# A change to a kernel

A Trainium2 kernel in raw Bass. Each change is traced through the code before it is run; then its result is given, and at the end why.

## The inputs

From the reference program:

~~~python
D_MODEL = 1024
BATCH = 1
SEQ = 512
DEPTH = 2
DEC_BATCH = 8
DEC_SEQ = 4
PAST_LEN = 4096
PAGE_SIZE = 128
D_MIX = 2 * D_MODEL
D_CONV = D_MIX // 2
D_SSD = D_MIX - D_CONV
SSD_HEAD_DIM = 64
SSD_HEADS = D_SSD // SSD_HEAD_DIM
SSD_GROUPS = 2
SSD_HEADS_PER_GROUP = SSD_HEADS // SSD_GROUPS
SSD_STATE = 128
SSD_CONV = 4
SSD_CHUNK = 128
SHORT_CONV = 3
D_XBC = D_SSD + 2 * SSD_GROUPS * SSD_STATE
D_IN_PROJ = 3 * D_CONV + D_SSD + D_XBC + SSD_HEADS
D_FF = 2816
N_EXPERTS = 8
TOP_K = 2
D_FF_EXPERT = D_FF // TOP_K
N_DENSE = (DEPTH + 1) // 2
N_MOE = DEPTH // 2
EPS = 1e-6
kernel_name = 'hymba_style_shortconv_ssd_hybrid_step'
~~~

The reference program's inputs, by name, type and shape:

~~~text
x_prompt: float32 [1, 512, 1024]
x_sample: float32 [8, 4, 1024]
c_prompt: float32 [1, 1024]
c_sample: float32 [8, 1024]
state_conva: float32 [2, 8, 2, 1024]
state_convb: float32 [2, 8, 3, 1536]
state_ssm: float32 [2, 8, 16, 64, 128]
ada_w: float32 [2, 1024, 6144]
ada_b: float32 [2, 6144]
norm_pre_mix: float32 [2, 1024]
norm_post_mix: float32 [2, 1024]
norm_pre_ffn: float32 [2, 1024]
norm_post_ffn: float32 [2, 1024]
w_in: float32 [2, 1024, 5648]
w_out: float32 [2, 2048, 1024]
conva_w: float32 [2, 3, 1024]
convb_w: float32 [2, 4, 1536]
convb_b: float32 [2, 1536]
dt_bias: float32 [2, 16]
a_log: float32 [2, 16]
d_skip: float32 [2, 16]
ssd_norm: float32 [2, 1024]
ffd_w_gate: float32 [1, 1024, 2816]
ffd_w_up: float32 [1, 1024, 2816]
ffd_w_down: float32 [1, 2816, 1024]
moe_router: float32 [1, 1024, 8]
moe_w_gate: float32 [1, 8, 1024, 1408]
moe_w_up: float32 [1, 8, 1024, 1408]
moe_w_down: float32 [1, 8, 1408, 1024]
~~~

## The kernel

This version passes the check below. Parts that the changes do not touch are left out, as marked.

~~~python
from contextlib import ExitStack
import numpy as np
import concourse.bass as bass
from concourse import mybir
ALU = mybir.AluOpType
ACT = mybir.ActivationFunctionType
F32 = mybir.dt.float32
F32R = mybir.dt.float32r
AX_X = mybir.AxisListType.X
P = 128
D = 1024
KT = D // P
SEQ = 512
NB, TS = 8, 4
NS = NB * TS
T = SEQ + NS
HALF = T // 2
DEPTH = 2
HEADS, HD, NST = 16, 64, 128
GROUPS = 2
GH = HEADS // GROUPS
GT = KT // GROUPS
CH = 128
NCH = SEQ // CH
XBC = 12
FT = 11
NE = 8
NEXP = (2, NE)
SLAB = KT * P
SLABMAX = FT * P
# ... lines 31 to 36 stand in the diff
        out[name] = (at, at + n)
        at += n
# ... lines 39 to 46 stand in the diff
LAYER_PAIRS = [(N_XBC + N_MIX + 2 * KT) // 2 + n * EP for n in NEXP]
class Tally:
    def __init__(self, sem, engine):
        self.sem, self.engine, self.base, self.n = sem, engine, 0, 0
    def step(self, ins):
        ins.then_inc(self.sem, 1)
        self.n += 1
    def settle(self):
        self.engine.wait_ge(self.sem, self.base + self.n)
    def enter(self, i, each):
        outer = (self.base, self.n, each)
        self.base, self.n = self.base + self.n + i * each, 0
        return outer
    def leave(self, outer, times):
# ... lines 61 to 67 stand in the diff
    with ExitStack() as ctx:
        def sb(name, shape, dt=F32, where=ctx):
            return where.enter_context(nc.sbuf_tensor(name, shape, dt))
        def sem(name):
            return ctx.enter_context(nc.semaphore(name))
        raw = sb("raw", [P, 2, SLABMAX])
        whi = sb("whi", [P, 2, SLABMAX], F32R)
        wlo = sb("wlo", [P, 2, SLABMAX], F32R)
# ... lines 76 to 82 stand in the diff
        usb = sb("usb", [P, XBC, NB, 3 + TS])
# ... lines 84 to 90 stand in the diff
            mix = sb("mix", [P, XBC + KT, T], F32, mixer)
            usa = sb("usa", [P, KT, NB, 2 + TS], F32, mixer)
        with ExitStack() as experts:
            hid_hi = sb("hid_hi", [P, FT, T], F32R, experts)
            hid_lo = sb("hid_lo", [P, FT, T], F32R, experts)
            f = sb("f", [P, KT, T], F32, experts)
        ps = ctx.enter_context(nc.psum_tensor("ps", [P, 8, 512], F32))
        def con(name):
            a, b = CONST[name]
            return cst[:, a:b]
        def prm(layer, name):
            a, b = PACK[name]
            return par[:, layer, a:b]
# ... lines 104 to 110 left out
        def halves(v):
            return v.rearrange("p (a b) -> p a b", a=2)
        def seqs(v):
# ... lines 114 to 120 stand in the diff
        B0, C0 = KT, KT + GROUPS
        E = view(xreg, 0, GH, CH)
        Ce = view(xreg, 1024, GH, CH)
        S = view(xreg, 2048, GROUPS, GH * HD)
# ... lines 125 to 131 left out
        diag = view(wreg, 1280, 5, P)
# ... lines 133 to 149 left out
        cum = view(wreg, 5923, 5, HEADS)
# ... lines 151 to 153 left out
        dA_s = view(wreg, 6275, NB, HEADS)
# ... lines 155 to 157 left out
        sp_x = view(wreg, 4131, 5, HEADS)
# ... lines 159 to 175 left out
        PRIME = 2
        params_in, x_in = sem("params_in"), sem("x_in")
# ... lines 178 to 182 left out
        ada_landed = [sem("ada_landed0"), sem("ada_landed1")]
        ada_used = sem("ada_used")
        ada_out = sem("ada_out")
        cond_ready = sem("cond_ready")
        sq_ready, stat_done, rstd_ready = sem("sq_ready"), sem("stat_done"), sem("rstd_ready")
        smp_ready, t_ready, hhi_ready, h_ready = sem("smp_ready"), sem("t_ready"), sem("hhi_ready"), sem("h_ready")
        x_ready = sem("x_ready")
        act_steps, dve_steps = sem("act_steps"), sem("dve_steps")
        dt_done, dt_x, dt_e, dA_ready = sem("dt_done"), sem("dt_x"), sem("dt_e"), sem("dA_ready")
# ... lines 192 to 206 left out
        logits_done, router_x, router_e, comb_ready = (sem("logits_done"), sem("router_x"), sem("router_e"),
# ... lines 208 to 210 left out
        FIRST, USES = [], []
        pair = 0
        for L in range(DEPTH):
# ... lines 214 to 216 left out
        PAIRS = pair
        def bank(s):
            return ps[:, 2 * s:2 * s + 2, 0:HALF]
# ... lines 220 to 227 stand in the diff
        block = ctx.enter_context(nc.Block())
        @block.sync
        def _(sp):
# ... lines 231 to 236 stand in the diff
                    sp.wait_ge(lo_split, m * 2 + s + 1)
                    sp.dma_start(raw[:, s, 0:cols], src(s)).then_inc(raw_landed[s], 16)
            for L in range(DEPTH):
                first = FIRST[L]
                with sp.Fori(0, N_XBC // 2) as i:
                    load_pair(i + first["xbc"], lambda s: w_xbc[L, i * 2 + s], SLAB)
                with sp.Fori(0, N_MIX // 2) as i:
# ... lines 244 to 246 left out
                with sp.Fori(0, NEXP[L]) as e:
                    with sp.Fori(0, FT) as j:
                        load_pair(e * EP + j + first["exp"], lambda s: w_gu[L][e, j * 2 + s], SLAB)
                    with sp.Fori(0, N_DOWN // 2) as j:
                        load_pair(e * EP + j + (FT + first["exp"]), lambda s: w_dn[L][e, j * 2 + s], SLABMAX)
            sp.wait_ge(x_ready, DEPTH * 2 * KT)
            sp.dma_start(yT, xreg[:, :]).then_inc(y_out, 16)
# ... lines 254 to 265 stand in the diff
                    pool.dma_start(x_spill, xreg[:, :]).then_inc(spill_out, 16)
                pool.dma_start(usb[:, :, :, 0:3], s_convb[L].rearrange("p (k b t) -> p k b t", k=XBC, b=NB)
# ... lines 268 to 273 stand in the diff
                pool.wait_ge(xbc_ready, XBC * (L + 1) + 1)
                pool.wait_ge(dA_ready, L + 1)
                with pool.Fori(0, KT) as i:
                    pool.wait_ge(chunk_pe, i + (KT * L + 1))
                    for j in range(GT):
# ... lines 279 to 287 stand in the diff
                    for g in range(GROUPS):
                        pool.wait_ge(seq_new, i * 2 + (g + 1 + 2 * NB * L))
                        pool.dma_start(o_ss[L, i, g], S0[:, g, :]).then_inc(seq_out[g], 16)
# ... lines 291 to 296 stand in the diff
                pool.dma_start(o_as[L].rearrange("p (k b t) -> p k b t", k=KT, b=NB), usa[:, :, :, TS:TS + 2]
                               ).then_inc(windows_out, 16)
                pool.dma_start(o_bs[L].rearrange("p (k b t) -> p k b t", k=XBC, b=NB), usb[:, :, :, TS:TS + 3]
                               ).then_inc(windows_out, 16)
                pool.dma_start(o_ap[L], nap.rearrange("p k t -> p (k t)")).then_inc(windows_out, 16)
                pool.dma_start(o_bp[L], nbp.rearrange("p k t -> p (k t)")).then_inc(windows_out, 16)
                pool.wait_ge(stat_done, NORMS * L + GATE + 2)
# ... lines 304 to 313 stand in the diff
            def hi(m, s, cols):
                act.wait_ge(raw_landed[s], m * 16 + 16)
                act.wait_ge(slabs_used, m * 2 + (s + 1))
                nc.scalar.copy(whi[:, s, 0:cols], raw[:, s, 0:cols]).then_inc(hi_split, 1)
            def used(m, s):
                act.wait_ge(slabs_used, m * 2 + (s + 1 + PRIME))
            def make_rstd(idx, n, to):
# ... lines 321 to 323 left out
                nc.scalar.activation(to, to, ACT.Exp, scale=-0.5).then_inc(rstd_ready, 1)
            def modulate(L, nth, shift):
                act.wait_ge(smp_ready, 2 * L + nth + 1)
                nc.scalar.copy(h_hi[:, :, SEQ:T], smp).then_inc(hhi_ready, 1)
                base = (2 * L + nth) * KT
                outer = None
                with act.Fori(0, KT) as k:
                    outer = st.enter(k, 1)
                    act.wait_ge(t_ready, k + (base + 1))
                    st.step(nc.scalar.activation(sq[:, k, 0:SEQ], sq[:, k, 0:SEQ], ACT.Identity,
                                                 scale=coef[:, k, 0:1], bias=mod[:, L, k + shift, 0:1]))
# ... lines 335 to 341 stand in the diff
            act.wait_ge(x_in, 16)
            for L in range(DEPTH):
                first = FIRST[L]
# ... lines 345 to 391 left out
                act.wait_ge(taken[1], first["outA"] + 1)
# ... lines 393 to 400 left out
                with act.Fori(0, KT // 2) as i:
                    for s in range(2):
# ... lines 403 to 406 left out
                        nc.scalar.copy(h_hi[:, i * 2 + s, :], yb_t[s]).then_inc(ybhi_ready, 1)
                for g in range(GROUPS):
                    act.wait_ge(seq_in[g], 16 * (NB + 1) * (L + 1))
                act.wait_ge(windows_out, 64 * (L + 1))
                act.wait_ge(yb_ready, KT * (L + 1))
                with act.Fori(0, KT // 2) as i:
                    for s in range(2):
                        used(i + first["outB"], s)
                        hi(i + (first["outB"] + 1), s, SLAB)
                        act.wait_ge(taken[s], i + (first["outB"] + 2))
# ... lines 417 to 426 left out
                def expert(e, last):
                    m0 = e * EP + first["exp"]
# ... lines 429 to 455 left out
                for k in range(KT):
                    act.wait_ge(taken[k % 2], first["exp"] + EP * NEXP[L] - (N_DOWN // 2) + k // 2 + 2)
# ... lines 458 to 460 left out
        def _(dve):
# ... lines 462 to 467 left out
            def used(m, s):
                dve.wait_ge(slabs_used, m * 2 + (s + 1 + PRIME))
            def link(ins):
                st.step(ins)
                st.settle()
# ... lines 473 to 485 left out
            def modulate(L, nth, idx, gain, shift, scale):
# ... lines 487 to 489 left out
                dve.wait_ge(rstd_ready, NORMS * L + idx + 1)
                times_rstd_samples(x)
                v.tensor_tensor(by_seq(smp), by_seq(smp), over(mod[:, L, shift * KT:(shift + 1) * KT, 1:NM], TS),
                                ALU.add).then_inc(smp_ready, 1)
# ... lines 494 to 502 left out
            def residual(L, idx, gain, gate, src, old):
                coefficients(L, gain, gate, False)
                dve.wait_ge(rstd_ready, NORMS * L + idx + 1)
                times_rstd_samples(src)
                link(v.tensor_tensor(x[:, :, SEQ:T], smp, old[:, :, SEQ:T], ALU.add))
                with dve.Fori(0, KT) as k:
                    outer = st.enter(k, 1)
                    link(v.tensor_tensor(sq[:, k, 0:SEQ], src[:, k, 0:SEQ], rstd[:, 0:SEQ], ALU.mult))
                    v.scalar_tensor_tensor(x[:, k, 0:SEQ], sq[:, k, 0:SEQ], coef[:, k, 0:1], old[:, k, 0:SEQ],
                                           ALU.mult, ALU.add).then_inc(x_ready, 1)
                st.leave(outer, KT)
            def convolve(weights, taps, i, windows, tails, bias, before):
# ... lines 515 to 520 left out
                for j in range(taps):
# ... lines 522 to 526 left out
                    else:
# ... lines 528 to 531 left out
                        if j < taps - 1:
                            st.step(last)
                last.then_inc(conv_done, 1)
            dve.sem_inc(lo_split, PRIME)
            dve.sem_inc(taken[0], 1)
            dve.sem_inc(taken[1], 1)
            dve.sem_inc(conv_done, 1)
            dve.sem_inc(xbc_ready, 1)
# ... lines 540 to 569 stand in the diff
                dve.wait_ge(dt_x, 2 * L + 2)
                link(v.tensor_scalar(sp_r, sp_t, -1.0, None, ALU.add))
# ... lines 572 to 579 left out
                v.tensor_tensor(dA_s[0:NS], dA[0:NS, NCH:NCH + 1, :].broadcast_to([NS, NB, HEADS]),
                                over(con("in_seq")[0:NS], HEADS), ALU.mult).then_inc(dA_ready, 1)
                dve.wait_ge(windows_in, 32 * (L + 1))
                with dve.Fori(0, N_XBC // 2) as i:
                    outer = st.enter(i, 2 * 9)
                    for s in range(2):
                        t = i * 2 + s
                        dve.wait_ge(taken[s], i + (first["xbc"] + 2))
# ... lines 588 to 595 left out
                st.step(v.tensor_copy(cum[:, 0:NCH, :], ps[:, 7, 0:64].rearrange("p (c h) -> p c h", c=NCH)))
                link(v.tensor_copy(cum[0:NS, NCH, :], ps[0:NS, 7, 128:144]))
                st.step(v.tensor_tensor(wend[:, 0:NCH, :], ps[:, 7, 64:128].rearrange("p (c h) -> p c h", c=NCH),
                                        cum[:, 0:NCH, :], ALU.subtract))
                v.tensor_tensor(wend[0:NS, NCH, :], ps[0:NS, 7, 144:160], cum[0:NS, NCH, :], ALU.subtract
# ... lines 601 to 606 stand in the diff
                                        con("tri_seq")[0:NS].unsqueeze(1).broadcast_to([NS, GROUPS, NS]), ALU.mult))
                xT_s = ps[0:NS, 4:6, :].rearrange("p a (h d) -> p (a h) d", d=HD)
                st.step(v.tensor_tensor(xdt_s[0:NS].rearrange("p (h d) -> p h d", h=HEADS), xT_s,
                                        over(dt_t[0:NS, NCH, :], HD), ALU.mult))
                st.step(v.tensor_tensor(xe_s[0:NS].rearrange("p (h d) -> p h d", h=HEADS), xT_s,
                                        over(wend[0:NS, NCH, :], HD), ALU.mult))
# ... lines 613 to 623 left out
                with dve.Fori(0, KT) as i:
                    outer = st.enter(i, 7 + 7 + 2 + 2 + 3)
                    c, h0 = i // 2, (i % 2) * GH
                    mA, mB = i * 2 + first["mix"], i * 2 + (first["mix"] + 1)
                    lo(mB, 0, SLAB)
                    dve.wait_ge(chunk_pe, i + (KT * L + 2))
                    st.step(v.tensor_scalar(Bm[0:NS], Bt_s[0:NS], con("in_seq")[0:NS, bass.ds(i, 1)], None, ALU.mult))
# ... lines 631 to 638 stand in the diff
                                            over(dt_t[:, c, bass.ds(h0, GH)], HD), ALU.mult))
                    st.step(v.tensor_tensor(xe.rearrange("p (h d) -> p h d", h=GH), xT_c,
                                            over(wend[:, c, bass.ds(h0, GH)], HD), ALU.mult))
                    link(v.tensor_tensor(E, ps[:, 4:6, :].rearrange("p a (h t) -> p (a h) t", h=4),
                                         over(cum[:, c, bass.ds(h0, GH)], CH), ALU.subtract))
                    v.tensor_scalar(E, E, 0.0, None, ALU.min).then_inc(chunk_seg, 1)
                    dve.wait_ge(chunk_act, i * 2 + (2 + 2 * KT * L))
                    v.tensor_tensor(E, E, cbm.unsqueeze(1).broadcast_to([P, GH, CH]), ALU.mult).then_inc(chunk_G, 1)
# ... lines 647 to 664 left out
                    for g in range(GROUPS):
                        v.tensor_tensor(S0[:, g, :], S0[:, g, :], ps[:, 4 + g, :], ALU.add).then_inc(seq_new, 1)
# ... lines 667 to 669 left out
                    for j in range(GT):
                        y = mix[:, (i % 2) * GT + j, bass.ds(c * CH, CH)]
                        ins = v.scalar_tensor_tensor(y, y, prm(L, "d_skip")[:, bass.ds((i % 2) * GT + j, 1)],
# ... lines 673 to 675 left out
                    ins.then_inc(units_free, 1)
# ... lines 677 to 680 left out
                st.step(v.tensor_tensor(yt[0:HD], yo_s[0:HD], ec[0:HD, :, 0, :], ALU.mult))
                st.step(v.tensor_tensor(yt[HD:P], yo_s[HD:P], ec[HD:P, :, 1, :], ALU.mult))
                link(v.tensor_tensor(xs[:, :, SEQ:T], xs[:, :, SEQ:T], over(prm(L, "d_skip"), NS), ALU.mult))
                link(v.tensor_tensor(yt, yt, yd_s, ALU.add))
                link(v.tensor_tensor(xs[:, :, SEQ:T], xs[:, :, SEQ:T], yt, ALU.add))
                with dve.Fori(0, KT) as k:
# ... lines 687 to 692 stand in the diff
                        for s in range(2):
                            k = i * 2 + s + GT * g
                            v.scalar_tensor_tensor(yb_t[s], mix[:, k, :], prm(L, "ssd_norm")[:, bass.ds(k, 1)], rg[g],
                                                   ALU.mult, ALU.mult).then_inc(ybf_ready, 1)
                            dve.wait_ge(ybhi_ready, k + (KT * L + 1))
                            v.tensor_tensor(h_lo[:, k, :], yb_t[s], h_hi[:, k, :].bitcast(F32), ALU.subtract
                                            ).then_inc(yb_ready, 1)
                            lo(i + (first["outA"] + 1 + GT // 2 * g), s, SLAB)
                for s in range(2):
                    dve.wait_ge(taken[s], first["outB"] + 1)
                with dve.Fori(0, KT // 2) as i:
                    for s in range(2):
                        used(i + first["outB"], s)
# ... lines 706 to 716 stand in the diff
                    dve.wait_ge(logits_done, 1)
                    st.step(v.tensor_copy(pr[:, 0:NCH, :], ps[:, 7, 0:32].rearrange("p (c e) -> p c e", c=NCH)))
                    link(v.tensor_copy(pr[0:NS, NCH, :], ps[0:NS, 7, 32:40]))
                    link(v.tensor_reduce(pm, pr, axis=AX_X, op=ALU.max))
                    v.tensor_tensor(pr, pr, over(pm, NE), ALU.subtract).then_inc(router_x, 1)
# ... lines 722 to 726 left out
                    with dve.Fori(0, NCH + 1) as c:
                        outer = st.enter(c, 5)
# ... lines 729 to 733 left out
                        link(v.tensor_tensor(cmp, cmp, cmq, ALU.add))
                        link(v.tensor_reduce(rank[:, c, :], cmp, axis=AX_X, op=ALU.add))
                    st.leave(outer, NCH + 1)
                    link(v.tensor_scalar(rank, rank, 2.0, None, ALU.is_lt))
                    link(v.tensor_tensor(comb[:, :, :], rank, pr, ALU.mult))
# ... lines 739 to 747 stand in the diff
                    tiles = (e + sum(NEXP[:L])) * FT
                    def gate_up(j, cols):
                        m = m0 + j
# ... lines 751 to 754 left out
                        lo(m + 1, 0, cols)
                        used(m, 1)
# ... lines 757 to 764 stand in the diff
                    if L:
                        v.tensor_tensor(diag, ident.unsqueeze(1).broadcast_to([P, 5, P]),
                                        comb[:, :, bass.ds(e, 1)].broadcast_to([P, 5, P]), ALU.mult
                                        ).then_inc(diag_ready, 1)
                    with dve.Fori(0, FT - 1) as j:
                        outer = st.enter(j, 1 if L else 0)
                        gate_up(j, SLAB)
                    st.leave(outer, FT - 1)
                    gate_up(FT - 1, SLABMAX)
                    def down(j, cols):
                        for s in range(2):
                            dve.wait_ge(hid_ready, tiles + (FT + 1))
                            used(m0 + FT + j, s)
                            f_k = halves(f[:, j * 2 + s, :])
# ... lines 779 to 793 stand in the diff
            def slab(m, s, kt, a_hi, a_lo):
                pe.wait_ge(lo_split, m * 2 + (s + 1 + PRIME))
                pe.wait_ge(taken[s], m + 1)
                n = 0
                for k in range(kt):
                    for w, a in ((whi, a_hi), (whi, a_lo), (wlo, a_hi)):
                        for half in range(2):
                            ins = mm(ps[:, 2 * s + half, 0:HALF], w[:, s, k * P:(k + 1) * P],
# ... lines 802 to 816 stand in the diff
                    pe.wait_ge(sq_ready, 5 * KT * L + base + n + 1)
                    for half in range(2):
                        ins = mm(to[:, half, :], ones, src(k)[:, half * HALF:(half + 1) * HALF], start=(n == 0),
                                 stop=(n == len(ks) - 1))
                ins.then_inc(stat_done, 1)
            def by_token(to, n, weights):
                for c in range(NCH + 1):
                    rows = CH if c < NCH else NS
                    for part in range(2):
                        h = (h_hi, h_lo)[part]
                        for k in range(KT):
                            ins = mm(to[0:rows, n * c:n * (c + 1)], h[:, k, c * CH:c * CH + rows].bitcast(F32),
                                     weights[:, n * k:n * (k + 1)], start=(part + k == 0),
                                     stop=(part == 1 and k == KT - 1))
                return ins
            pe.sem_inc(slabs_used, PRIME)
# ... lines 833 to 845 stand in the diff
                pe.wait_ge(dA_ready, L + 1)
                dA_p = dA[:, 0:NCH, :].rearrange("p c h -> p (c h)")
                mm(ps[:, 7, 0:64], tri, dA_p, start=True, stop=True)
# ... lines 849 to 858 stand in the diff
                    nc.tensor.transpose(ps[0:NS, 6, g * P:(g + 1) * P], mix[:, B0 + g, SEQ:T], ident)
                for g in range(GROUPS):
                    mm(ps[0:NS, 6, 256 + NS * g:256 + NS * (g + 1)], mix[:, B0 + g, SEQ:T], mix[:, C0 + g, SEQ:T],
                       start=True, stop=True)
                for h in range(HEADS):
                    ins = mm(ps[:, 7, NS * h:NS * (h + 1)], dA[0:NS, NCH, h:h + 1].to_broadcast([NS, P]),
                             con("tri_seq")[0:NS], start=True, stop=True)
                ins.then_inc(smp_pe, 1)
                pe.wait_ge(smp_G, L + 1)
                for h in range(HEADS):
                    a = HD * (h % 2)
                    ins = mm(ps[a:a + HD, 6, (h // 2) * NS:(h // 2 + 1) * NS], xdt_s[0:NS, h * HD:(h + 1) * HD],
                             E_s[0:NS, h, :], start=True, stop=True)
                ins.then_inc(smp_y, 1)
                if L == 0:
                    pe.sem_inc(chunk_pe, 1)
                with pe.Fori(0, NCH) as c:
                    for g in range(GROUPS):
# ... lines 877 to 881 left out
                        for j in range(GT):
                            nc.tensor.transpose(ps[:, 6, j * P:(j + 1) * P], x_st[j], ident)
                        nc.tensor.transpose(ps[:, 7, 0:NST], B_st, ident)
                        for gg in range(GROUPS):
                            pe.wait_ge(seq_in[gg], i * 16 + (16 + 16 * (NB + 1) * L))
# ... lines 887 to 895 stand in the diff
                                     dA_st[:, h:h + 1].to_broadcast([P, P]), tri, start=True, stop=True)
                        ins.then_inc(chunk_pe, 1)
                        slab(mA, 1, KT, h_hi, h_lo)
                        slab(mB, 0, KT, h_hi, h_lo)
                        pe.wait_ge(chunk_G, i + (KT * L + 1))
                        pe.wait_ge(chunk_Ce, i + (KT * L + 1))
                        for h in range(GH):
                            a = HD * (h % 2)
                            to = ps[a:a + HD, 7, (h // 2) * CH:(h // 2 + 1) * CH]
                            mm(to, xdt[:, h * HD:(h + 1) * HD], E[:, h, :], start=True, stop=False)
                            mm(to, S[:, g, h * HD:(h + 1) * HD], Ce[:, h, :], start=False, stop=True)
                        mm(ps[:, 6, :], Bt, xe, start=True, stop=True).then_inc(chunk_y, 1)
                        for gg in range(GROUPS):
                            ins = mm(ps[:, 4 + gg, :], Bm[0:NS, gg * NST:(gg + 1) * NST],
                                     xe_s[0:NS, gg * GH * HD:(gg + 1) * GH * HD], start=True, stop=True)
                        ins.then_inc(seq_pe, 1)
                        slab(mB, 1, KT, h_hi, h_lo)
# ... lines 913 to 919 stand in the diff
                        slab(i + first["outA"], s, KT, ya_hi, ya_lo)
                pe.wait_ge(yb_ready, KT * (L + 1))
                with pe.Fori(0, KT // 2) as i:
# ... lines 923 to 959 stand in the diff
    a = {k: np.asarray(v) for k, v in inputs.items()}
    def tiles(w):
        *lead, k, n = w.shape
        w = w.reshape(*lead, k // P, P, n // P, P)
        d = len(lead)
        return np.ascontiguousarray(np.moveaxis(w, (d + 2, d + 1, d, d + 3), (d, d + 1, d + 2, d + 3))).reshape(
            *lead, n // P, P, k)
    def by_feature(v):
# ... lines 968 to 974 stand in the diff
        cols = [by_feature(a["ada_b"][L]), by_feature(a["norm_pre_mix"][L]), by_feature(a["norm_post_mix"][L]),
                by_feature(a["norm_pre_ffn"][L]), by_feature(a["norm_post_ffn"][L]),
                np.moveaxis(by_feature(a["conva_w"][L]), 2, 1), np.moveaxis(by_feature(a["convb_w"][L]), 2, 1),
# ... lines 978 to 990 stand in the diff
    c = KT
    ff = a["ffd_w_gate"].shape[-1] // 2
    def gate_up(wg, wu):
        g, u = tiles(wg), tiles(wu)
        return np.stack([g, u], 2).reshape(g.shape[0], -1, P, D)
    def states(v):
        v = v.reshape(DEPTH, NB, v.shape[2], -1, P)
        return np.ascontiguousarray(v.transpose(0, 4, 3, 1, 2)).reshape(DEPTH, P, -1)
    split = a["ffd_w_gate"][0].reshape(D, 2, ff).transpose(1, 0, 2)
    splitu = a["ffd_w_up"][0].reshape(D, 2, ff).transpose(1, 0, 2)
    w_out = tiles(a["w_out"]).reshape(DEPTH, KT, P, 2, D).transpose(0, 3, 1, 2, 4)
    arrays = {
        "xT": by_feature(xall).reshape(P, -1),
# ... lines 1004 to 1013 stand in the diff
        "w_out": w_out.reshape(DEPTH, 2 * KT, P, D),
        "w_gu0": gate_up(split, splitu),
        "w_dn0": tiles(a["ffd_w_down"][0].reshape(2, ff, D)),
        "w_gu1": gate_up(a["moe_w_gate"][0], a["moe_w_up"][0]),
        "w_dn1": tiles(a["moe_w_down"][0]),
# ... lines 1019 to 1029 left out
    def rows(v, n, tile):
# ... lines 1031 to 1038 left out
~~~

## The check

Each version is built for the chip and then run in the instruction-level simulator with its race detector on. The run must end, and the outputs must be finite and agree with the reference within bounds. A version can fail by a data race, a semaphore race, a deadlock, NaN or inf, wrong values, a read of memory that it has not written, or a refusal by the build. The simulator fills memory that was never written with NaN and refuses most reads of bytes that still belong to an earlier tile.

## Change 1, to the kernel above

~~~diff
--- before.py
+++ after.py
@@ -31,6 +31,9 @@
 EPS = 1e-6
 MODS = 6 * KT
 NM = 1 + NB
+NG = 2 * MODS // 4
+MOD_AT = {(0, "pre_mix"): (4, 5), (0, "cum"): (6,), (0, "gate"): (7,), (0, "post_mix"): (8, 9), (0, "pre_ffn"): (10, 11),
+          (0, "post_ffn"): (20, 21), (1, "pre_mix"): (22, 23)}
 def columns(*fields):
     at, out = 0, {}
     for name, n in fields:
@@ -39,8 +42,8 @@
     return out, at
 PACK, NPACK = columns(("ada_b", MODS), ("pre_mix", KT), ("post_mix", KT), ("pre_ffn", KT), ("post_ffn", KT),
                       ("conva", 3 * KT), ("convb", 4 * XBC), ("convb_b", XBC), ("ssd_norm", KT), ("d_skip", KT),
-                      ("w_dt", KT * HEADS), ("dt_bias", HEADS), ("a_log", HEADS), ("router", KT * NE))
-CONST, NCONST = columns(("tri", P), ("ident", P), ("ones", P), ("tri_seq", NS), ("same_seq", NS), ("in_seq", NB),
+                      ("w_dt", KT * HEADS), ("dt_bias", HEADS), ("a_log", HEADS))
+CONST, NCONST = columns(("tri", P), ("ident", P), ("ones", 1), ("tri_seq", NS), ("same_seq", NS), ("in_seq", NB),
                         ("eps", 1), ("before", NE * NE))
 N_XBC, N_MIX, N_GU, N_DOWN = XBC, 4 * KT, 2 * FT, KT
 EP = (N_GU + N_DOWN) // 2
@@ -61,7 +64,7 @@
         base, n, each = outer
         assert self.n == each, (self.n, each)
         self.base, self.n = base, n + times * each
-def hybrid_decoder(nc, xT, cT, pack, const, s_conva, s_convb, s_ssm, w_ada, w_xbc, w_mix, w_out, w_gu0, w_dn0, w_gu1,
+def hybrid_decoder(nc, xT, cT, pack, const, w_router, s_conva, s_convb, s_ssm, w_ada, w_xbc, w_mix, w_out, w_gu0, w_dn0, w_gu1,
                    w_dn1, yT, o_ap, o_bp, o_sp, o_as, o_bs, o_ss):
     x_spill = nc.dram_tensor("x_spill", [P, KT * T], F32).ap()
     w_gu, w_dn = (w_gu0, w_gu1), (w_dn0, w_dn1)
@@ -76,7 +79,9 @@
         adaw = sb("adaw", [P, 2, SLAB])
         cst = sb("cst", [P, NCONST])
         par = sb("par", [P, DEPTH, NPACK])
-        cond = sb("cond", [P, KT, NM])
+        cond = sb("cond", [P, KT, 32])
+        modT = sb("modT", [P, 4, 32])
+        router = sb("router", [P, KT * NE])
         mod = sb("mod", [P, DEPTH, MODS, NM])
         coef = sb("coef", [P, KT, NM])
         comb = sb("comb", [P, 5, NE])
@@ -84,7 +89,7 @@
         h_hi = sb("h_hi", [P, KT, T], F32R)
         h_lo = sb("h_lo", [P, KT, T], F32R)
         xreg = sb("xreg", [P, KT * T])
-        wreg = sb("wreg", [P, 6560])
+        wreg = sb("wreg", [P, 6480])
         with ExitStack() as mixer:
             ya_hi = sb("ya_hi", [P, KT, T], F32R, mixer)
             ya_lo = sb("ya_lo", [P, KT, T], F32R, mixer)
@@ -114,7 +119,7 @@
             return v.rearrange("p (b t) -> p b t", b=NB)
         def over(v, n):
             return v.unsqueeze(len(v.shape)).broadcast_to([*v.shape, n])
-        ident, tri, ones = con("ident"), con("tri"), con("ones")
+        ident, tri, ones = con("ident"), con("tri"), con("ones").to_broadcast([P, P])
         x = view(xreg, 0, KT, T)
         xs = mix[:, 0:KT, :]
         z = mix[:, XBC:XBC + KT, :]
@@ -220,8 +225,8 @@
         NORMS = 6
         PRE_MIX, GATE, POST_MIX, PRE_FFN, POST_FFN = 0, 1, 3, 4, 5
         SQ = {PRE_MIX: 0, GATE: 8, POST_MIX: 16, PRE_FFN: 24, POST_FFN: 32}
-        ada_ps = ps[:, 6, 0:2 * NM]
-        ada_ps4 = ps[:, 7, 288:288 + 4 * NM]
+        def mod_bank(place, n):
+            return {"cum": 6, "gate": 4, "post_ffn": 4 + n % 2}.get(place, 6 + n % 2)
         def sums(idx):
             b = 4 + 2 * (idx % 2)
             return ps[:, b:b + 2, 0:HALF]
@@ -231,6 +236,7 @@
             sp.dma_start(cond[:, :, :].rearrange("p k b -> p (k b)"), cT).then_inc(params_in, 16)
             sp.dma_start(cst[:, :], const).then_inc(params_in, 16)
             sp.dma_start(par[:, :, :].rearrange("p l n -> p (l n)"), pack).then_inc(params_in, 16)
+            sp.dma_start(router[:, :], w_router).then_inc(params_in, 16)
             sp.dma_start(xreg[:, :], xT).then_inc(x_in, 16)
             def load_pair(m, src, cols):
                 for s in range(2):
@@ -254,12 +260,15 @@
             sp.wait_ge(y_out, 16)
         @block.gpsimd
         def _(pool):
-            def ada_load(a2):
-                for s in range(2):
-                    pool.wait_ge(ada_used, a2 * 2 + s + 1)
-                    pool.dma_start(adaw[:, s, :], w_ada[a2 * 2 + s]).then_inc(ada_landed[s], 16)
-            with pool.Fori(0, KT) as i:
-                ada_load(i)
+            def ada_load(n):
+                for q in range(4):
+                    pool.wait_ge(ada_used, n * 4 + (q + 1))
+                    pool.dma_start(adaw[:, q % 2, :], w_ada[n, q]).then_inc(ada_landed[q % 2], 16)
+            def ada_loads(L, place):
+                for n in MOD_AT.get((L, place), ()):
+                    ada_load(n)
+            with pool.Fori(0, 4) as n:
+                ada_load(n)
             for L in range(DEPTH):
                 if L:
                     pool.wait_ge(x_ready, 2 * KT * L)
@@ -268,6 +277,8 @@
                                ).then_inc(windows_in, 16)
                 pool.dma_start(usa[:, :, :, 0:2], s_conva[L].rearrange("p (k b t) -> p k b t", k=KT, b=NB)
                                ).then_inc(windows_in, 16)
+                ada_loads(L, "pre_mix")
+                ada_loads(L, "cum")
                 pool.wait_ge(h_ready, (2 * L + 1) * KT)
                 for g in range(GROUPS):
                     pool.dma_start(S0[:, g, :], s_ssm[L, 0, g]).then_inc(seq_in[g], 16)
@@ -279,9 +290,6 @@
                         nc.gpsimd.tensor_copy(x_st[j], mix[:, (i % 2) * GT + j, bass.ds((i // 2) * CH, CH)])
                     nc.gpsimd.tensor_copy(B_st, mix[:, i % 2 + B0, bass.ds((i // 2) * CH, CH)])
                     nc.gpsimd.tensor_copy(dA_st, dA[:, i // 2, bass.ds((i % 2) * GH, GH)]).then_inc(staged, 1)
-                    if L == 0:
-                        for q in range(2):
-                            ada_load(i * 2 + (KT + q))
                     pool.wait_ge(chunk_act, i * 2 + (1 + 2 * KT * L))
                     nc.gpsimd.tensor_tensor(Ce, Ce, mix[:, i % 2 + C0, bass.ds((i // 2) * CH, CH)].unsqueeze(
                         1).broadcast_to([P, GH, CH]), ALU.mult).then_inc(chunk_Ce, 1)
@@ -291,6 +299,7 @@
                     for g in range(GROUPS):
                         pool.wait_ge(seq_out[g], i * 16 + (16 + 16 * NB * L))
                         pool.dma_start(S0[:, g, :], s_ssm[L, (i + 1) % NB, g]).then_inc(seq_in[g], 16)
+                ada_loads(L, "gate")
                 pool.wait_ge(ya_ready, KT * (L + 1))
                 pool.wait_ge(units_free, (KT + 1) * (L + 1))
                 pool.dma_start(o_sp[L], xreg[:, 2048:3072]).then_inc(state_out, 16)
@@ -304,10 +313,13 @@
                 if L:
                     pool.wait_ge(spill_out, 16 * L)
                 pool.dma_start(z.rearrange("p k t -> p (k t)"), x_spill if L else xT).then_inc(x_back, 16)
+                ada_loads(L, "post_mix")
+                ada_loads(L, "pre_ffn")
                 pool.wait_ge(windows_out, 64 * (L + 1))
                 if L == 0:
-                    with pool.Fori(0, MODS // 2) as i:
-                        ada_load(i + MODS // 2)
+                    with pool.Fori(0, N_DOWN) as n:
+                        ada_load(n + NG // 2)
+                ada_loads(L, "post_ffn")
         @block.scalar
         def _(act):
             st = Tally(act_steps, act)
@@ -335,7 +347,7 @@
                     st.settle()
                     nc.scalar.copy(h_hi[:, k, 0:SEQ], sq[:, k, 0:SEQ]).then_inc(hhi_ready, 1)
                 st.leave(outer, KT)
-            act.wait_ge(params_in, 48)
+            act.wait_ge(params_in, 64)
             nc.scalar.activation(cond[:, :, :], cond[:, :, :], ACT.Silu).then_inc(cond_ready, 1)
             for s in range(2):
                 hi(0, s, SLAB)
@@ -540,30 +552,41 @@
             dve.sem_inc(hid_ready, 1)
             for s in range(2):
                 lo(0, s, SLAB)
-            dve.wait_ge(params_in, 48)
-            def ada_take(L, a2, pairs, tile, at):
-                dve.wait_ge(ada_used, a2 * 2 + (2 * pairs + PRIME))
-                v.tensor_tensor(mod[:, L, bass.ds(tile, 2 * pairs), :], at.rearrange("p (k b) -> p k b", b=NM),
-                                over(prm(L, "ada_b")[:, bass.ds(tile, 2 * pairs)], NM), ALU.add
-                                ).then_inc(ada_out, pairs)
-            with dve.Fori(0, KT) as i:
-                ada_take(0, i, 1, i * 2, ada_ps)
+            dve.wait_ge(params_in, 64)
+            def ada_take(L, n, g, b):
+                dve.wait_ge(ada_used, n * 4 + (4 + PRIME))
+                dve.wait_ge(ada_out, n + 1)
+                rows = ps[0:32, b, :].rearrange("p (t r b) -> p t r b", t=4, r=4)
+                for r in range(4):
+                    st.step(v.transpose(modT[32 * r:32 * r + 32, :, :], rows[:, :, r, :]))
+                st.settle()
+                v.tensor_tensor(mod[:, L, bass.ds(g * 4, 4), :], modT[:, :, 0:NM],
+                                over(prm(L, "ada_b")[:, bass.ds(g * 4, 4)], NM), ALU.add).then_inc(ada_out, 1)
+            def ada_takes(L, place):
+                for n in MOD_AT.get((L, place), ()):
+                    ada_take(n // (NG // 2), n, n % (NG // 2), mod_bank(place, n))
+                    dve.wait_ge(ada_out, n + 2)
+            with dve.Fori(0, 4) as n:
+                outer = st.enter(n, 4)
+                ada_take(0, n, n, 6)
+            st.leave(outer, 4)
             for L in range(DEPTH):
                 first = FIRST[L]
                 if L == 0:
-                    dve.wait_ge(ada_out, KT + 1)
+                    dve.wait_ge(ada_out, 4 + 1)
                     dve.wait_ge(x_in, 16)
                 else:
-                    dve.wait_ge(ada_out, MODS + 1)
+                    dve.wait_ge(ada_out, 22 + 1)
                 modulate(L, 0, PRE_MIX, "pre_mix", 0, 1)
+                ada_takes(L, "pre_mix")
                 dve.wait_ge(h_ready, (2 * L + 1) * KT)
                 link(v.memset(ub[:, 0:3], 0.0))
                 link(v.memset(sp_x, 0.0))
                 dve.wait_ge(dt_done, L + 1)
                 bias = prm(L, "dt_bias").unsqueeze(1).broadcast_to([P, NCH, HEADS])
-                st.step(v.tensor_tensor(sp_x[:, 0:NCH, :], ps[:, 7, 0:64].rearrange("p (c h) -> p c h", c=NCH), bias,
+                st.step(v.tensor_tensor(sp_x[:, 0:NCH, :], ps[:, 5, 0:64].rearrange("p (c h) -> p c h", c=NCH), bias,
                                         ALU.add))
-                link(v.tensor_tensor(sp_x[0:NS, NCH, :], ps[0:NS, 7, 64:80], prm(L, "dt_bias")[0:NS], ALU.add))
+                link(v.tensor_tensor(sp_x[0:NS, NCH, :], ps[0:NS, 5, 64:80], prm(L, "dt_bias")[0:NS], ALU.add))
                 v.scalar_tensor_tensor(sp_e, sp_x, -1.0, sp_x, ALU.mult, ALU.min).then_inc(dt_x, 1)
                 dve.wait_ge(dt_e, 2 * L + 1)
                 v.tensor_scalar(sp_t, sp_e, 1.0, None, ALU.add).then_inc(dt_x, 1)
@@ -601,6 +624,7 @@
                                 ).then_inc(cum_x, 1)
                 dve.wait_ge(cum_e, L + 1)
                 link(v.tensor_tensor(wend, wend, dt_t, ALU.mult))
+                ada_takes(L, "cum")
                 dve.wait_ge(smp_pe, L + 1)
                 st.step(v.tensor_copy(Bt_s[0:NS], ps[0:NS, 6, 0:256]))
                 st.step(v.tensor_tensor(cbm_s[0:NS], ps[0:NS, 6, 256:320].rearrange("p (g t) -> p g t", g=GROUPS),
@@ -631,8 +655,6 @@
                     st.step(v.tensor_copy(Bt, ps[:, 7, 0:NST]))
                     st.step(v.tensor_copy(yo_s[:, :, bass.ds(i * TS, TS)],
                                           ps[:, 7, 256:288].rearrange("p (k t) -> p k t", k=KT)))
-                    if L == 0:
-                        ada_take(0, i * 2 + KT, 2, i * 4 + 2 * KT, ada_ps4)
                     st.step(v.tensor_tensor(cbm, ps[:, 7, NST:2 * NST], tri, ALU.mult))
                     xT_c = ps[:, 6, :].rearrange("p (h d) -> p h d", h=GH)
                     st.step(v.tensor_tensor(xdt.rearrange("p (h d) -> p h d", h=GH), xT_c,
@@ -687,6 +709,7 @@
                     dve.wait_ge(gz_ready, k + (KT * L + 1))
                     v.tensor_tensor(mix[:, k, :], mix[:, k, :], mix[:, k + XBC, :], ALU.mult).then_inc(gy_ready, 1)
                 dve.wait_ge(gy_ready, KT * (L + 1))
+                ada_takes(L, "gate")
                 for g in range(GROUPS):
                     dve.wait_ge(rstd_ready, NORMS * L + GATE + 1 + g)
                     with dve.Fori(0, GT // 2) as i:
@@ -706,11 +729,11 @@
                         m_k = halves(x[:, i * 2 + s, :])
                         v.tensor_tensor(m_k, m_k, bank(s), ALU.add).then_inc(taken[s], 1)
                         lo(i + (first["outB"] + 1), s, SLAB)
-                if L == 0:
-                    dve.wait_ge(ada_out, MODS // 2 + 1)
                 dve.wait_ge(x_back, 16 * (L + 1))
                 residual(L, POST_MIX, "post_mix", 2, x, z)
+                ada_takes(L, "post_mix")
                 modulate(L, 1, PRE_FFN, "pre_ffn", 3, 4)
+                ada_takes(L, "pre_ffn")
                 if L:
                     dve.wait_ge(h_ready, (2 * L + 2) * KT)
                     link(v.memset(pr, 0.0))
@@ -739,9 +762,6 @@
                     link(v.tensor_reduce(pm, comb[:, :, :], axis=AX_X, op=ALU.add))
                     link(v.reciprocal(pm, pm))
                     link(v.tensor_tensor(comb[:, :, :], comb[:, :, :], over(pm, NE), ALU.mult))
-                else:
-                    for q in range(4):
-                        ada_take(1, MODS // 2 + q, 1, 2 * q, ada_ps)
                 link(v.memset(f[:, :, :], 0.0))
                 def expert(e, last):
                     m0 = e * EP + first["exp"]
@@ -757,8 +777,6 @@
                         dve.wait_ge(hid_ready, tiles + j + 1)
                         v.tensor_tensor(halves(tb), bank(1), halves(ta), ALU.mult).then_inc(taken[1], 1)
                         lo(m + 1, 1, cols)
-                        if L == 0 and cols == SLAB:
-                            ada_take(1, e * (FT - 1) + j + (MODS // 2 + 4), 1, (e * (FT - 1) + j + 4) * 2, ada_ps)
                         dve.wait_ge(hidhi_ready, tiles + j + 1)
                         v.tensor_tensor(hid_lo[:, j, :], tb, hid_hi[:, j, :].bitcast(F32), ALU.subtract
                                         ).then_inc(hid_ready, 1)
@@ -779,15 +797,20 @@
                             v.tensor_tensor(f_k, f_k, bank(s), ALU.add).then_inc(taken[s], 1)
                             if cols:
                                 lo(m0 + FT + 1 + j, s, cols)
+                        if L == 0:
+                            ada_take(1, e * (N_DOWN // 2) + j + NG // 2, e * (N_DOWN // 2) + j, 6)
                     with dve.Fori(0, N_DOWN // 2 - 1) as j:
+                        outer = st.enter(j, 0 if L else 4)
                         down(j, SLABMAX)
+                    st.leave(outer, N_DOWN // 2 - 1)
                     down(N_DOWN // 2 - 1, 0 if last else SLAB)
                 with dve.Fori(0, NEXP[L] - 1) as e:
-                    outer2 = st.enter(e, FT if L else 0)
+                    outer2 = st.enter(e, FT if L else 4 * N_DOWN // 2)
                     expert(e, False)
                 st.leave(outer2, NEXP[L] - 1)
                 expert(NEXP[L] - 1, L == DEPTH - 1)
                 residual(L, POST_FFN, "post_ffn", 5, f[:, :, :], x)
+                ada_takes(L, "post_ffn")
         @block.tensor
         def _(pe):
             mm = nc.tensor.matmul
@@ -802,15 +825,17 @@
                                      a[:, k, half * HALF:(half + 1) * HALF], start=(n < 2), stop=(n >= 6 * kt - 2))
                             n += 1
                 ins.then_inc(slabs_used, 1)
-            def ada_pair(a2, to, first=True):
-                if first:
-                    pe.wait_ge(ada_out, a2 + 1)
-                for s in range(2):
-                    pe.wait_ge(ada_landed[s], a2 * 16 + 16)
-                    for k in range(KT):
-                        ins = mm(to[:, s * NM:(s + 1) * NM], adaw[:, s, k * P:(k + 1) * P], cond[:, k, :],
-                                 start=(k == 0), stop=(k == KT - 1))
+            def ada_group(n, b, strict=True):
+                pe.wait_ge(ada_out, n + (1 if strict else 0))
+                for q in range(4):
+                    pe.wait_ge(ada_landed[q % 2], n * 32 + (16 * (q // 2) + 16))
+                    for k in range(2):
+                        ins = mm(ps[0:32, b, :], cond[:, 2 * q + k, :], adaw[:, q % 2, 512 * k:512 * (k + 1)],
+                                 start=(q + k == 0), stop=(q + k == 4))
                     ins.then_inc(ada_used, 1)
+            def ada_groups(L, place):
+                for n in MOD_AT.get((L, place), ()):
+                    ada_group(n, mod_bank(place, n), n % 2 == 0)
             def sums_of(L, idx, src, ks, base):
                 to = sums(idx)
                 for n, k in enumerate(ks):
@@ -833,13 +858,14 @@
             pe.sem_inc(ada_used, PRIME)
             pe.sem_inc(ada_out, 1)
             pe.wait_ge(cond_ready, 1)
-            with pe.Fori(0, KT) as i:
-                ada_pair(i, ada_ps)
+            with pe.Fori(0, 4) as n:
+                ada_group(n, 6)
             for L in range(DEPTH):
                 first = FIRST[L]
                 sums_of(L, PRE_MIX, lambda k: sq[:, k, :], range(KT), SQ[PRE_MIX])
+                ada_groups(L, "pre_mix")
                 pe.wait_ge(h_ready, (2 * L + 1) * KT)
-                by_token(ps[:, 7, :], HEADS, prm(L, "w_dt")).then_inc(dt_done, 1)
+                by_token(ps[:, 5, :], HEADS, prm(L, "w_dt")).then_inc(dt_done, 1)
                 with pe.Fori(0, N_XBC // 2) as i:
                     for s in range(2):
                         slab(i + first["xbc"], s, KT, h_hi, h_lo)
@@ -849,10 +875,13 @@
                 mm(ps[:, 7, 64:128], ones, dA_p, start=True, stop=True)
                 mm(ps[0:NS, 7, 128:144], con("tri_seq")[0:NS], dA[0:NS, NCH, :], start=True, stop=True)
                 mm(ps[0:NS, 7, 144:160], con("same_seq")[0:NS], dA[0:NS, NCH, :], start=True, stop=True)
-                mm(ps[:, 7, 160:288], ones[0:NS, :], dA_s[0:NS].rearrange("p b h -> p (b h)"), start=True, stop=True
+                mm(ps[:, 7, 160:288], con("ones")[0:NS].to_broadcast([NS, P]), dA_s[0:NS].rearrange("p b h -> p (b h)"), start=True, stop=True
                    ).then_inc(cum_done, 1)
+                ada_groups(L, "cum")
                 pe.wait_ge(xbc_ready, XBC * (L + 1) + 1)
                 pe.wait_ge(cum_e, L + 1)
+                if L == 0:
+                    pe.wait_ge(ada_out, 6 + 2)
                 for k in range(KT):
                     nc.tensor.transpose(ps[0:NS, 4 + k // GT, (k % GT) * P:(k % GT + 1) * P], mix[:, k, SEQ:T], ident)
                 for g in range(GROUPS):
@@ -887,9 +916,6 @@
                         for k in range(KT):
                             mm(ps[:, 7, 256 + TS * k:256 + TS * (k + 1)], S0[:, k // GT, (k % GT) * P:(k % GT + 1) * P],
                                mix[:, C0 + k // GT, bass.ds(i * TS + SEQ, TS)], start=True, stop=True)
-                        if L == 0:
-                            for q in range(2):
-                                ada_pair(i * 2 + (KT + q), ada_ps4[:, 2 * NM * q:2 * NM * (q + 1)], q == 0)
                         mm(ps[:, 7, NST:2 * NST], B_st, mix[:, C0 + g, bass.ds(c * CH, CH)], start=True, stop=True)
                         for h in range(GH):
                             ins = mm(ps[:, 4 + h // 4, (h % 4) * CH:(h % 4 + 1) * CH],
@@ -913,7 +939,10 @@
                 pe.wait_ge(ya_ready, KT * (L + 1))
                 for s in range(2):
                     slab(first["outA"], s, KT, ya_hi, ya_lo)
+                ada_groups(L, "gate")
                 for g in range(GROUPS):
+                    if L == 0 and g == 1:
+                        pe.wait_ge(ada_out, 7 + 2)
                     sums_of(L, GATE + g, lambda k: z[:, k, :], range(GT * g, GT * (g + 1)), SQ[GATE] + GT * g)
                 with pe.Fori(1, KT // 2) as i:
                     for s in range(2):
@@ -923,37 +952,35 @@
                     for s in range(2):
                         slab(i + first["outB"], s, KT, h_hi, h_lo)
                 sums_of(L, POST_MIX, lambda k: sq[:, k, :], range(KT), SQ[POST_MIX])
+                pe.wait_ge(rstd_ready, NORMS * L + POST_MIX + 1)
+                ada_groups(L, "post_mix")
                 sums_of(L, PRE_FFN, lambda k: sq[:, k, :], range(KT), SQ[PRE_FFN])
-                if L == 0:
-                    ada_pair(MODS // 2, ada_ps)
-                    ada_pair(MODS // 2 + 1, ada_ps)
+                ada_groups(L, "pre_ffn")
                 pe.wait_ge(h_ready, (2 * L + 2) * KT)
                 if L:
-                    by_token(ps[:, 7, :], NE, prm(L, "router")).then_inc(logits_done, 1)
-                else:
-                    ada_pair(MODS // 2 + 2, ada_ps)
-                    ada_pair(MODS // 2 + 3, ada_ps)
+                    by_token(ps[:, 7, :], NE, router).then_inc(logits_done, 1)
                 def expert(e):
                     m0 = e * EP + first["exp"]
                     if L:
                         pe.wait_ge(diag_ready, e + 1)
                         mm(ps[:, 4, :], ones, diag[:, 0:NCH, :].rearrange("p c t -> p (c t)"), start=True, stop=True)
-                        mm(ps[:, 5, 0:NS], ones[:, :], diag[:, NCH, 0:NS], start=True, stop=True
+                        mm(ps[:, 5, 0:NS], ones, diag[:, NCH, 0:NS], start=True, stop=True
                            ).then_inc(combb_done, 1)
-                    with pe.Fori(0, FT - 1) as j:
+                    with pe.Fori(0, FT) as j:
                         slab(m0 + j, 0, KT, h_hi, h_lo)
                         slab(m0 + j, 1, KT, h_hi, h_lo)
-                        if L == 0:
-                            ada_pair(e * (FT - 1) + j + (MODS // 2 + 4), ada_ps)
-                    slab(m0 + (FT - 1), 0, KT, h_hi, h_lo)
-                    slab(m0 + (FT - 1), 1, KT, h_hi, h_lo)
                     with pe.Fori(0, N_DOWN // 2) as j:
                         for s in range(2):
                             pe.wait_ge(hid_ready, (e + (sum(NEXP[:L]) + 1)) * FT + 1)
                             slab(m0 + FT + j, s, FT, hid_hi, hid_lo)
+                        if L == 0:
+                            ada_group(e * (N_DOWN // 2) + j + NG // 2, 6)
                 with pe.Fori(0, NEXP[L]) as e:
                     expert(e)
+                if L == 0:
+                    pe.wait_ge(ada_out, 19 + 2)
                 sums_of(L, POST_FFN, lambda k: sq[:, k, :], range(KT), SQ[POST_FFN])
+                ada_groups(L, "post_ffn")
 def kernel(**inputs):
     import concourse.bacc as _bacc
     from concourse.bass_utils import run_bass_kernel_spmd as _run
@@ -968,7 +995,7 @@
         v = v.reshape(*v.shape[:-1], v.shape[-1] // P, P)
         return np.ascontiguousarray(np.moveaxis(v, (-1, -2), (0, 1)))
     xall = np.concatenate([a["x_prompt"].reshape(SEQ, D), a["x_sample"].reshape(NS, D)])
-    call = np.concatenate([a["c_prompt"], a["c_sample"]])
+    call = np.concatenate([a["c_prompt"], a["c_sample"], np.zeros((32 - NM, D), np.float32)])
     pack = []
     w_dt0 = a["w_in"].shape[-1] - HEADS
     for L in range(DEPTH):
@@ -978,13 +1005,12 @@
                 by_feature(a["convb_b"][L]), by_feature(a["ssd_norm"][L]),
                 by_feature(np.broadcast_to(a["d_skip"][L][:, None], (HEADS, HD)).reshape(-1)),
                 a["w_in"][L][:, w_dt0:].reshape(KT, P, HEADS).transpose(1, 0, 2),
-                np.broadcast_to(a["dt_bias"][L], (P, HEADS)), np.broadcast_to(a["a_log"][L], (P, HEADS)),
-                a["moe_router"][0].reshape(KT, P, NE).transpose(1, 0, 2)]
+                np.broadcast_to(a["dt_bias"][L], (P, HEADS)), np.broadcast_to(a["a_log"][L], (P, HEADS))]
         pack += [c.reshape(P, -1) for c in cols]
     s, q = np.arange(P)[:, None], np.arange(P)[None, :]
     s2, q2 = s, np.arange(NS)[None, :]
     e2 = np.arange(NE)
-    const = [(s <= q), (s == q), np.ones((P, P)), (s2 // TS == q2 // TS) & (s2 <= q2), (s2 // TS == q2 // TS),
+    const = [(s <= q), (s == q), np.ones((P, 1)), (s2 // TS == q2 // TS) & (s2 <= q2), (s2 // TS == q2 // TS),
              (s // TS == np.arange(NB)[None, :]), np.full((P, 1), EPS),
              np.broadcast_to((e2[None, :] < e2[:, None]).reshape(1, -1), (P, NE * NE))]
     w_in = tiles(a["w_in"][:, :, :w_dt0])
@@ -1004,10 +1030,11 @@
         "cT": by_feature(call).reshape(P, -1),
         "pack": np.concatenate(pack, 1),
         "const": np.concatenate([v.astype(np.float32) for v in const], 1),
+        "w_router": a["moe_router"][0].reshape(KT, P, NE).transpose(1, 0, 2).reshape(P, -1),
         "s_conva": states(a["state_conva"]),
         "s_convb": states(a["state_convb"]),
         "s_ssm": a["state_ssm"].reshape(DEPTH, NB, GROUPS, GH * HD, NST).transpose(0, 1, 2, 4, 3),
-        "w_ada": tiles(a["ada_w"]).reshape(DEPTH * MODS, P, D),
+        "w_ada": a["ada_w"].reshape(DEPTH, 4, 2, P, NG // 2, 512).transpose(0, 4, 1, 3, 2, 5).reshape(NG, 4, P, 2 * 512),
         "w_xbc": w_in[:, 4 * c:],
         "w_mix": np.stack([w_in[:, c:2 * c], w_in[:, 2 * c:3 * c], w_in[:, 0:c], w_in[:, 3 * c:4 * c]], 2).reshape(
             DEPTH, 4 * c, P, D),
~~~

### Trace

1. Hunks in order.
- Constants: NG = 2*48//4 = 24 groups; MOD_AT places groups 4..11, 20..23. `ones` shrinks to one column; router leaves the pack.
- SBUF: cond [P,8,32], modT [P,4,32], router [P,64]; wreg 6560 to 6480.
- `ones` becomes a step-0 broadcast. `mod_bank` picks bank 6, 4, 6/7 or 4/5.
- sync: a fourth params load; the waits on params_in become 64.
- Pool: `ada_load(n)` makes four DMAs into adaw slots q%2, placed by MOD_AT; the mid-loop loads go.
- DVE: `ada_take` waits, makes four 32-row transposes into modT, adds the bias, increments ada_out. dt moves to bank 5.
- PE: `ada_group` with cond stationary and 512 moving columns, one bank; waits on ada_out added.
- Host: cT padded to 32 rows; w_ada regrouped; w_router added.

2. Group counts. The first loop covers 0..3. Layer 0 places: 4,5 | 6 | 7 | 8,9 | 10,11. The expert loop: NEXP[0]=2 times N_DOWN//2=4 gives 8 groups, 12..19. Then 20,21 in post_ffn and 22,23 in layer 1 pre_mix. Pool: 0..3, 4..11, `ada_load(n + NG // 2)` for n<8 gives 12..19, then 20,21, 22,23. All three engines agree on order and total 24.

3. Does mod arrive before use? Group g holds tiles 4g..4g+3. Pre-mix needs tiles 0..15 (shift 0, scale 1): groups 0..3, `wait_ge(ada_out, 4 + 1)`. The gate at index 2 needs 16..23: groups 4,5, taken after modulate. Shift 3 and scale 4 need 24..39: groups 6 (cum), 7 (gate), 8, 9 (post_mix, before modulate). Gate 5 needs 40..47: groups 10,11 (pre_ffn). Layer 1: groups 12..15 (tiles 0..15) from the expert loop; `wait_ge(ada_out, 22 + 1)` covers groups to 21. Layer 1 gate 2: groups 16,17; 18..21 for 3 and 4; 22,23 for 5. All in time. ACT reads mod in modulate after t_ready, which DVE raises after its own ada_out waits.

4. ada_used values. PE primes 2, one step per q. Load n,q waits n*4+q+1: load 0,q0 needs 1, q1 needs 2, q2 needs 3, so after the first group quarter. Slot q%2 is freed by the quarter two earlier. Landing: slot s gets two per group; PE waits n*32 + 16*(q//2)+16. For n=1,q=2: 32+32=64, the fourth load of slot 0. The next load on a slot is issued only after PE used the previous, so one DMA is in flight per semaphore. DVE waits n*4+4+2, all four quarters. This closes.

5. Accumulation. `start=(q + k == 0)`, `stop=(q + k == 4)`: last is q=3,k=1, sum 4; q=3,k=0 is 3, so only the last stops. Output ps[0:32, b, 512]; the start clears quadrant 0 of the bank. K-tile 2q+k matches host layout: ada_w reshaped (DEPTH,4,2,P,12,512), transposed to (L,12,4,P,2,512); row index (q*2+k)*128+p. NG first index L*12+g. Correct.

6. The stationary operand is [128,32], output partitions 32. cond 32 columns, all loaded (zeros pad), Silu(0)=0; finite. cT by_feature gives [P,8,32] reshaped, matches. cond and adaw are both F32, matmul legal.

7. Transposes. `rows = ps[0:32,b].rearrange("p (t r b) -> p t r b", t=4, r=4)` gives column t*128+r*32+b. v.transpose input [32,4,32] with row stride 128, output modT[32r:32r+32, 4, 32]. Blocks of 32×32: modT[32r+b, t, j] = ps[j, t*128+r*32+b]. That is feature p=32r+b of tile t for row j. `modT[:, :, 0:NM]` is right. A 4-byte 32×32 transpose from PSUM at partition 0 into partitions 32r: DVE supports 32×32 blocks; the Trainium skill's Vector page states 32×32 blocks and does not say that an output quadrant must match the single input's. Only one input, so its two-input hang rule does not apply.

8. Tally. The four st.step increments per take sit under `st.enter(n, 4)` in the first loop. In the expert loop, `st.enter(j, 0 if L else 4)` over 3 trips, then a fourth down: 16 per expert = 4*N_DOWN//2 = 4*8//2 = 16. Layer 0's gate_up enters 0 for 10 trips. Other steps in expert: FT for L only. Agrees. The takes at straight-line places simply add to n.

9. modT reuse: the next take overwrites modT while the previous add reads it? ada_takes waits `ada_out, n + 2` after each. In loops, take n waits ada_out >= n+1 at its head: initial 1 plus n adds. Closed. ada_out now steps by 1 each.

10. PE strictness. `ada_group(n, b, n % 2 == 0)`: odd n waits ada_out >= n, which means take n-2 done. For pairs 4,5 in banks 6,7: group 5 in bank 7 needs group 3's take, from bank 6; its bank 7 is otherwise free? Singles: 6 is even (strict), 7 is not: waits ada_out>=7, take 5 done. Its bank is 4; who last used bank 4?

11. Pre_mix, L=0: PE sums_of(PRE_MIX) uses idx 0: banks 4,5. Groups 4,5 go to 6,7. Previous contents of 6: group 3, strict wait 4+1. Layer 1: 22 is strict, banks 6,7; earlier occupants: group 19 in bank 6 (taken), and sums of POST_FFN (idx 5: 6+... b=4+2*1=6), banks 6,7. ACT reads those in make_rstd; DVE's residual waits rstd_ready before x_ready, and layer-1 sq_ready follows x; PE's sums_of(PRE_MIX) waits sq_ready at 5*KT*L. That orders them. Groups 20,21 in post_ffn go to 4,5 while sums sit in 6,7. Occupants of 4,5: PRE_FFN sums idx 4: b=4, consumed before h_ready. Closed. In layer 1 post_ffn has no entries.

12. dt in bank 5. by_token writes ps[:,5] after h_ready, by which time PRE_MIX sums in 4,5 were read for rstd. DVE reads 5 at dt_done. Meanwhile groups 4,5 taken from 6,7 with DVE before its h_ready wait. Then the cum matmuls write bank 7 after `dA_ready`, which DVE raises after taking group 5. Closed.

13. "cum": group 6 in bank 6, n even: ada_out>=7, so group 5's take is done. Bank 6's earlier group 4 taken. DVE takes it after cum_e. PE then waits `ada_out, 6 + 2`=8 before transposes into bank 6. Closed. Pool: groups 4,5,6 are loaded before `h_ready`; Pool loading 6 needs PE to use group 5, which precedes PE's h_ready; Pool's last quarter loads need used counts reached by group 6 q0,q1, which is after `dA_ready` and the xbc slabs. Pool blocks there before issuing seq loads.

14. Does that block close a cycle? Group 6 q2 waits ada_used 27; PE gives it after cum_done matmuls, needing dA_ready, xbc slabs (DVE/ACT convolution). DVE waits windows_in 32, issued by Pool before ada_loads. xbc slabs need sync loads only. DVE then at `ada_takes("cum")` needs group 6, which PE runs after cum_done. Pool's q2 goes out after q0 is used. No cycle.

15. "gate": group 7, bank 4. Pool issues it after its chunk loop; PE runs it after two outA slabs, which need ya_ready. Pool's own `wait_ge(ya_ready…)` follows the load, so no dependence. Pool's q2 needs PE at group 7 q0; PE there needs ya_ready from ACT/DVE: z gate slabs done earlier. DVE take follows gy_ready and precedes rstd waits. Pool later must issue state_out/windows_out and DMA reads of S; who waits on those before ya_ready? ACT's windows_out wait is after ybhi. outA slabs slot use: `taken` for slab outA+0 needs DVE's and ACT's consumption of the last mix slabs, earlier. xreg/o_sp loads are later. Bank 4's prior reader: DVE's seq_new add and residual chunk reads, before units_free and gy; ya_ready comes after mixer loop? PE's last bank 4 matmul seq_pe is read by DVE in the seq_new add; outA slab 1 waits `lo_split`, raised by DVE after that add. The lines between are partly left out, but the seq_new add in the unit loop is printed.

16. Does sums_of(GATE) collide? GATE idx 1: banks 6,7; GATE+1 idx 2: banks 4,5. g==1 waits `ada_out, 7 + 2` = 9, take 7 done. DVE take 7 needs gy_ready, from ACT/DVE, and `ada_used` from PE's group 7, issued before. Closed.

17. "post_mix": POST_MIX idx 3 sums in 6,7; PE waits rstd_ready for NORMS*L+4, then groups 8 (bank 6), 9 (bank 7). rstd_ready counts 1 per norm; ACT is done reading. PRE_FFN sums go to 4,5. Groups 10 (strict 11: 9 taken), 11 banks 6,7; group 11 waits ada_out>=11: take 9 done, bank 7. Closed. Pool's loads of 8,9 follow stat_done and x_back; DVE's residual needs x_back, issued first. Group 12 bank 6 waits 13: closes group 10 and 11.

18. Expert loop: ada_group after down slabs; DVE take after both down takes per j. Pool runs n=0..7 behind windows_out. PE waits ada_out >= n+1: group 12+j's predecessor taken by DVE in prior j. In layer 0 no diag use. After: PE waits ada_out 21, POST_FFN sums in 6,7 safe.

19. `ones` as a step-0 stationary [P,P] and moving? `mm(to, ones, src)`: stationary broadcast. The kernel already passes `to_broadcast` as lhsT for dA columns, so the operand form is accepted; Silicon FWL notes concern non-fp32 only. A plain shrink of 80 equals 5*16, one view.

20. SBUF growth per partition: cond 8*(32-9)*4=736, modT 512, router 256; minus wreg 320, cst 127*4=508, par 2*64*4=512. Net 1504-1340 = +164 bytes. Small; the total is not formed here.

21. Weighing: no fault follows from the printed lines. The riskiest access is group 7 into bank 4 with its loose wait, closed by the slab waits on `lo_split` before it and by `pe.wait_ge(ada_out, 7 + 2)` after; the next is PE's bank 6 reuse, closed by `6 + 2`. The forecast is a pass, with residual doubt over hidden wreg views and the DVE transpose across quadrants.

Verdict before the run: it passes the check (chance of passing: 72 in 100).

### Result

The version failed with a data race.

~~~text
PsumBankConflict: PSUM bank conflict (core 0): PE WRITE(ps) and the earlier DVE READ(ps) both use PSUM bank 4, partitions 0-31, and nothing orders them: the earlier instruction is DVE instruction #797 and engine PE is only synchronized with DVE instructions through #779.
Prior Instruction I-3753 : DVE StreamTranspose out=[dt.float32@modT_set+12288:[[128, 32], [1, 128]]] in=[dt.float32@ps_set+2144:[[4096, 32], [128, 4], [1, 32]]]  update:S[dve_steps]++1
Current Instruction I-6926 :  PE Matmult wait:S[sq_ready]>=41 out=[dt.float32@ps_set+2048:[[4096, 128], [1, 272]]] in=[dt.float32@wreg_set:[[6480, 128], [1, 272]], dt.float32@cst_set+256:[[394, 128], [0, 128]]] start_tensor_calc=True stop_tensor_calc=False tile_size=(128, 128) tile_position=(0, 0) 
~~~

## Trying a fix

The PE write waits for sq_ready>=41, which is 5*KT*1+0+0+1: the first PRE_MIX sum of layer 1, into banks 4 and 5. The DVE read at ps_set+2144 (2048+96, r=3) is the last transpose of group 20, which mod_bank("post_ffn") puts in bank 4. DVE runs residual, whose x_ready leads to sq_ready, and only then ada_takes(L, "post_ffn"); so sq_ready says nothing of takes 20 and 21. PE's last waits on ada_out are for 21, covering take 19. The change's post_ffn entry with its banks 4 and 5 set this off. A repair that keeps banks 4 and 5 must order both takes before the sums: ada_out starts at 1, so take 21 makes it 23. A PE wait after the groups keeps their placement; banks 6 and 7 still hold the POST_FFN sums.

~~~diff
--- before.py
+++ after.py
@@ -982,4 +982,6 @@
                 sums_of(L, POST_FFN, lambda k: sq[:, k, :], range(KT), SQ[POST_FFN])
                 ada_groups(L, "post_ffn")
+                if L == 0:
+                    pe.wait_ge(ada_out, 21 + 2)
 def kernel(**inputs):
     import concourse.bacc as _bacc
~~~

PE reaches the layer 1 sums only after both takes, so banks 4 and 5 are free. Takes 20 and 21 need PE's groups 20 and 21, already issued, and no later PE work, so no cycle forms. The increment to 24 follows layer 1 modulate, which needs those sums, so the wait counts cleanly. Groups 22 and 23 and the layer 1 dt and cum writes are ordered by h_ready and dA_ready. Doubt remains over layer 1 code or values not yet reached. Chance of passing: 88 in 100.

The patched version passed the check.

The run confirms that the added wait orders takes 20 and 21 before layer 1's sums; the patched version was not run on a chip. It is a cure that gives up the overlap of those sums with the takes. Moving DVE's `ada_takes(L, "post_ffn")` above `residual` would likely serve too. That `x_ready` leads to `sq_ready` rests on left-out lines. The forecast's `h_ready` does not order groups 22 and 23: `ada_groups(L, "pre_mix")` stands before that wait.

## Why change 1 failed

A PE write to a bank and quadrant needs a wait on something raised after DVE's last read of it. Before the change `ada_ps` and `ada_ps4` lay in banks 6 and 7, so no ada read touched bank 4. On a chip, by the Trainium skill's page "PSUM — Partial Sum Buffer", two engines in one bank and quadrant at the same time collide, with wrong data and status 1004; the sums could also overwrite untaken modulation values.

The trace in hindsight. Step 11 failed. It wrote "Groups 20,21 in post_ffn go to 4,5 while sums sit in 6,7" and then checked only the earlier occupants of banks 4 and 5 before closing. The later writer was not followed, although the same step had begun with "sums_of(PRE_MIX) uses idx 0: banks 4,5"; for layer 1 it looked only at groups 22 and 23 in banks 6 and 7.

It also let "DVE's residual waits rstd_ready before x_ready, and layer-1 sq_ready follows x" stand for the boundary. That chain orders the residual, not the takes behind it.

Step 3 found `wait_ge(ada_out, 22 + 1)`, but that is a DVE wait and holds nothing on PE. Step 10's own reading, odd n showing only take n-2 done, applied to n = 21 exposes the gap. Step 21's claim that no fault follows from the printed lines falls with it.

To carry over. When results are moved to other PSUM banks, follow each bank forward to its next writer, across the layer boundary too, and check that this writer's engine waits on a semaphore raised after the last read, not on one raised before it.
